# A change to a kernel

A Trainium2 kernel in Tile. Each change is traced through the code before it is run; then its result is given, and at the end why.

## The inputs

From the reference program:

~~~python
D_MODEL = 1024
BATCH = 1
SEQ = 1024
DEPTH = 1
DEC_BATCH = 8
DEC_SEQ = 8
PAST_LEN = 2048
PAGE_SIZE = 128
N_HEADS = 8
QK_NOPE = 64
QK_ROPE = 32
V_DIM = 64
Q_LORA = 256
KV_LORA = 256
MLA_WIDTH = N_HEADS * V_DIM
ATTN_SCALE = 1.0 / math.sqrt(QK_NOPE + QK_ROPE)
ROPE_BASE = 10000.0
Q_BLOCK = 128
LRU_WIDTH = 512
LRU_BLOCKS = 8
LRU_BLOCK = LRU_WIDTH // LRU_BLOCKS
CONV_W = 4
LRU_C = 8.0
EPS = 1e-6
IN_WIDTHS = (Q_LORA, KV_LORA, QK_ROPE, MLA_WIDTH, LRU_WIDTH, LRU_WIDTH, D_MODEL, D_MODEL)
IN_COLS = sum(IN_WIDTHS)
kernel_name = 'hybrid_mla_rglru_decode_step'
~~~

The reference program's inputs, by name, type and shape:

~~~text
x_prompt: float32 [1, 1024, 1024]
x_sample: float32 [8, 8, 1024]
c_prompt: float32 [1, 1024]
c_sample: float32 [8, 1024]
cache_ckv: float32 [1, 160, 128, 256]
cache_kpe: float32 [1, 160, 128, 32]
state_conv: float32 [1, 8, 3, 512]
state_lru: float32 [1, 8, 512]
page_table: int32 [8, 16]
ada_w: float32 [1, 1024, 3072]
ada_b: float32 [1, 3072]
norm_w: float32 [1, 1024]
w_in: float32 [1, 1024, 4128]
q_norm_w: float32 [1, 256]
kv_norm_w: float32 [1, 256]
w_uq: float32 [1, 256, 8, 96]
w_uk: float32 [1, 256, 8, 64]
w_uv: float32 [1, 256, 8, 64]
conv_w: float32 [1, 4, 512]
conv_b: float32 [1, 512]
lru_wa: float32 [1, 8, 64, 64]
lru_ba: float32 [1, 512]
lru_wx: float32 [1, 8, 64, 64]
lru_bx: float32 [1, 512]
lru_lambda: float32 [1, 512]
w_oa: float32 [1, 512, 1024]
w_ob: float32 [1, 512, 1024]
w_out: float32 [1, 1024, 1024]
final_norm_w: float32 [1024]
~~~

## The kernel

This version passes the check below. Parts that the changes do not touch are left out, as marked.

~~~python
import math
from contextlib import ExitStack
import concourse.bass as bass
import concourse.tile as tile
from concourse import bass_utils, mybir
from concourse._compat import with_exitstack
from concourse.masks import make_identity
F32 = mybir.dt.float32
F32R = mybir.dt.float32r
BF16 = mybir.dt.bfloat16
I32 = mybir.dt.int32
AF = mybir.ActivationFunctionType
OP = mybir.AluOpType
AX = mybir.AxisListType
PSUM = bass.MemoryType.PSUM
P = 128
D = 1024
NP = 1024
NB, NT = 8, 8
NS = NB * NT
N = NP + NS
KC = D // P
H = 8
PAGES = 16
EPS = 1e-6
SCALE = 1.0 / math.sqrt(96.0)
NEG = -1e30
GRP = [(0, 364), (364, 362), (726, 362)]
NU = 3 + NP + NB * 11
NC = NU - 3
CGRP = [(0, 372), (372, 370), (742, 370)]
V_BSH, V_BSC, V_NW, V_QW, V_CW, V_CB, V_BA, V_BX, V_LAM, V_H0, V_ST = 0, 8, 16, 24, 26, 42, 46, 50, 54, 58, 90
V_ALL = V_ST + 4 * 24
C_SEL, C_SELP, C_SELS, C_SUB, C_ALL = 0, 16, 144, 208, 209
@with_exitstack
def trunk_step(ctx: ExitStack, tc: tile.TileContext, a, o):
    nc = tc.nc
    V, S, G, T = nc.vector, nc.scalar, nc.gpsimd, nc.tensor
    PACE = 7.1
    def f(ap):
        return ap.bitcast(F32)
    def split(hi, lo, src):
        S.copy(hi, src)
        V.tensor_tensor(lo, src, f(hi), OP.subtract)
    clk = [0.0]
    def cost(out):
        return max(0.03, 4.18e-4 * math.prod(out.shape[1:]))
    def mm(out, lhs, rhs, start, stop):
        clk[0] += cost(out)
        T.matmul(out, lhs, rhs, start=start, stop=stop)
    def tp(out, x, eye):
        clk[0] += cost(out)
        T.transpose(out, x, eye)
    def mm4(out, lhs, rhs, start, stop, beside=1):
        clk[0] += 4 * cost(out) / beside
        T.matmul(out, lhs, rhs, start=start, stop=stop)
    def mm3(out, lhs, rhs, start, stop):
        clk[0] += 3 * cost(out)
        T.matmul(out, lhs[0], rhs[0], start=start, stop=False)
        T.matmul(out, lhs[0], rhs[1], start=False, stop=False)
        T.matmul(out, lhs[1], rhs[0], start=False, stop=stop)
    def pool(stack, name, bufs=1, **kw):
        return stack.enter_context(tc.tile_pool(name=name, bufs=bufs, reuse_waits="tile", **kw))
    const = pool(ctx, "const")
    state = pool(ctx, "state", 4)
    dram = ctx.enter_context(tc.tile_pool(name="dram", bufs=1, space=bass.MemoryType.DRAM))
    g_dram = dram.tile([20, P, N], F32, name="g_dram")
    vec = const.tile([P, V_ALL], F32, name="vec")
    cst = const.tile([P, C_ALL], F32, name="cst")
    sgs = const.tile([P, D], F32, name="sgs")
# ... lines 71 to 74 left out
    ident = const.tile([P, P], F32, name="ident")
    make_identity(nc, ident)
    ident_b = const.tile([P, P], BF16, name="ident_b")
    V.tensor_copy(ident_b, ident)
    ident_r = const.tile([P, P], F32R, name="ident_r")
    V.tensor_copy(ident_r, ident)
    mneg = const.tile([P, P], BF16, name="mneg")
    V.memset(mneg, 0.0)
    G.affine_select(mneg, mneg, pattern=[[-1, P]], compare_op=OP.is_ge, fill=NEG, base=0, channel_multiplier=1)
    nhalf = const.tile([P, 1], F32, name="nhalf")
    V.memset(nhalf, -0.5)
    epst = const.tile([P, 1], F32, name="epst")
    V.memset(epst, EPS)
    ats = const.tile([P, 4, NS], F32, name="ats")
    def rms_pow(out, ss, width, tmp):
        n = out.shape[0]
        G.tensor_scalar(tmp, ss, 1.0 / width, EPS, OP.mult, OP.add)
        G.tensor_tensor(out, tmp, nhalf[:n], OP.pow)
    w_u0 = [state.tile([P, KC, P], F32R, name=f"wu{x}", tag="L") for x in "hl"]
    L = {c: state.tile([P, NU], F32, name=f"L{c}", tag="L") for c in (2, 3)}
    with ExitStack() as px_:
        hp = pool(px_, "hp", side="right")
        rk = hp.tile([P, 9, 64], F32, name="rk")
        kvw = hp.tile([P, 256], F32, name="kvw")
        sc = hp.tile([P, KC, 32], F32, name="sc")
        hs = hp.tile([P, KC, NS], F32, name="hs")
        wp_ctx = ExitStack()
        wp = pool(wp_ctx, "wp", 2, side="right")
        hh = [hp.tile([P, N], F32R, name=f"hh{k}") for k in range(KC)]
        hl = [hp.tile([P, N], F32R, name=f"hl{k}") for k in range(KC)]
        def weights(src, halves=(0, 1), w=None):
            w = w or [wp.tile([P, KC, P], F32R, name=f"w{x}") for x in ("hi", "lo")]
            for j in halves:
                raw = wp.tile([P, 512], F32, name="wraw", bufs=3)
                raw = raw.rearrange("p (k j) -> p k j", k=KC // 2)
                nc.sync.dma_start(raw, src[:, 4 * j:4 * j + 4])
                split(w[0][:, 4 * j:4 * j + 4], w[1][:, 4 * j:4 * j + 4], raw)
            return w
        def u_evac(c, ps, g):
            s, n = GRP[g]
            m = min(n, NP - s)
            S.copy(L[c][:, 3 + s:3 + s + m], ps[:, :m])
            if m < n:
                S.copy(L[c][:, 3 + NP:].rearrange("p (b t) -> p b t", b=NB)[:, :, 3:],
                       ps[:, m:n].rearrange("p (b t) -> p b t", b=NB))
        with ExitStack() as pb, tc.manual_schedule(engines={mybir.EngineType.PE}):
            p1 = pool(pb, "p1", 2)
            pj = pool(pb, "pj1", 4, space=PSUM)
            pt = pool(pb, "pt1", 2, space=PSUM)
            px = pool(pb, "px1", 2, space=PSUM)
            S.activation(sc, cT, AF.Sigmoid)
            V.tensor_tensor(sc, sc, cT, OP.mult)
            lam = vec[:, V_LAM:V_LAM + 4]
            sp = const.tile([P, 8], F32, name="sp")
            sw = const.tile([P, 6, 4], F32, name="sw")
            V.tensor_scalar(sw[:, 0], lam, -1.0, None, OP.mult)
            V.tensor_tensor(sw[:, 1], sw[:, 0], lam, OP.min)
            S.activation(sw[:, 2], sw[:, 1], AF.Exp)
            V.tensor_scalar(sw[:, 3], sw[:, 2], 2.0, None, OP.add)
            V.reciprocal(sw[:, 3], sw[:, 3])
            V.tensor_tensor(sw[:, 3], sw[:, 3], sw[:, 2], OP.mult)
            V.tensor_tensor(sw[:, 4], sw[:, 3], sw[:, 3], OP.mult)
            V.tensor_scalar(sw[:, 5], sw[:, 4], 1.0 / 19, None, OP.mult)
            for n in range(8, 0, -1):
                V.scalar_tensor_tensor(sw[:, 5], sw[:, 5], 1.0 / (2 * n + 1), sw[:, 4], OP.add, OP.mult)
            V.scalar_tensor_tensor(sw[:, 5], sw[:, 5], 1.0, sw[:, 3], OP.add, OP.mult)
# ... lines 141 to 144 left out
            bsc1 = p1.tile([P, 8], F32, name="bsc1", bufs=1)
            V.tensor_scalar(bsc1, vec[:, V_BSC:V_BSC + 8], 1.0, None, OP.add)
            aff = p1.tile([P, KC, 2, 16], F32, name="aff", bufs=1)
            xT = p1.tile([P, KC, N], F32, name="xT", bufs=1)
            def ada_load(k):
                aw = p1.tile([P, KC, 256], F32, name="aw", bufs=3)
                nc.sync.dma_start(aw, a["ada_ss"][k])
                return aw
            def ada_sum(aw):
                ps = px.tile([P, 256], F32, name="pada", tag="px")
                for j in range(KC):
                    t = j % 4
                    T.matmul(ps[32 * t:32 * t + 32, :], sc[:, j, :], aw[:, j, :], start=j < 4, stop=j >= 4)
                sa = p1.tile([P, 256], F32, name="sa")
                S.copy(sa, ps)
                return sa
            def ada_turn(k, sa):
                ps = px.tile([P, 2, 4, 32], F32, name="padt", tag="px")
                for j in range(2):
                    T.transpose(ps[:, j].rearrange("p t c -> p (t c)"), sa[:, j * P:(j + 1) * P], ident)
                s = p1.tile([P, 2, 9], F32, name="ads")
                V.tensor_reduce(s, ps.rearrange("p j t c -> p j c t")[:, :, 0:9, :], AX.X, OP.add)
                V.tensor_scalar(aff[:, k, 0, 0:9], s[:, 0, :], vec[:, V_BSH + k:V_BSH + k + 1], None, OP.add)
                V.tensor_scalar(aff[:, k, 1, 0:9], s[:, 1, :], bsc1[:, k:k + 1], vec[:, V_NW + k:V_NW + k + 1],
                                OP.add, OP.mult)
            xs = {}
            def x_load(i):
                n = P if i < 8 else NS
                if i == 6:
                    xs[6] = p1.tile([P, KC, 256], F32, name="aw", bufs=3).rearrange("p a b -> p (a b)")
                    xs[6], xs[7] = xs[6][:, :D], xs[6][:, D:]
                elif i != 7:
                    xs[i] = p1.tile([P, D], F32, name="x", bufs=6)
                nc.sync.dma_start(xs[i][:n], a["xp"][i * P:(i + 1) * P] if i < 8 else a["xs"])
            def x_norm(i):
                n, x = P if i < 8 else NS, xs[i]
                st = p1.tile([P, 4], F32, name="st", bufs=4)
                S.activation(L[3][:n, :D], x[:n], AF.Square, accum_out=st[:n, 0:1])
                rms_pow(st[:n, 2:3], st[:n, 0:1], D, st[:n, 1:2])
                G.tensor_scalar(L[2][:n, i % 2 * P:i % 2 * P + P], ident[:n], 0.0, st[:n, 2:3], OP.mult, OP.add)
            xps = {}
            def x_turn(i):
                n, x = P if i < 8 else NS, xs[i]
                for j in range(2):
                    ps, tag = ((pt, "pt"), (pj, "pj"), (pj, "pj"))[(2 * i + j) % 3]
                    ps = xps[i, j] = ps.tile([P, 4, P], F32, name="pxt", tag=tag)
                    for k in range(4):
                        T.transpose(ps[:, k, :n], x[:n, (4 * j + k) * P:(4 * j + k + 1) * P], ident[:n, :n])
            def x_scale(i):
                n = P if i < 8 else NS
                ps = px.tile([P, P], F32, name="prr", tag="px")
                T.transpose(ps[:, :n], L[2][:n, i % 2 * P:i % 2 * P + P], ident[:n, :n])
                rr = L[2][:, 2 * P + i % 2 * P:2 * P + i % 2 * P + n]
                S.copy(rr, ps[:, :n])
                for j in range(2):
                    V.tensor_tensor(xT[:, 4 * j:4 * j + 4, i * P:i * P + n], xps[i, j][:, :, :n],
                                    rr.rearrange("p t -> p () t").to_broadcast((P, 4, n)), OP.mult)
            def h_part(k, s, n):
                h = L[2 + k % 2][:, :N]
                m = min(s + n, NP)
                G.tensor_scalar(h[:, s:m], xT[:, k, s:m], aff[:, k, 1, 0:1], aff[:, k, 0, 0:1], OP.mult, OP.add)
                if s + n > NP:
                    h3 = hs[:, k].rearrange("p (b t) -> p b t", b=NB)
                    V.tensor_tensor(h3, xT[:, k, NP:].rearrange("p (b t) -> p b t", b=NB),
                                    aff[:, k, 1, 1:9].rearrange("p b -> p b ()").to_broadcast((P, NB, NT)), OP.mult)
                    V.tensor_tensor(h3, h3, aff[:, k, 0, 1:9].rearrange("p b -> p b ()").to_broadcast((P, NB, NT)),
                                    OP.add)
                    split(hh[k][:, NP:], hl[k][:, NP:], hs[:, k])
                split(hh[k][:, s:m], hl[k][:, s:m], h[:, s:m])
            pu = {}
            def u_part(k, c, g):
                s, n = GRP[g]
                if k == 0:
                    pu[c, g] = (pj if g < 2 else pt).tile([P, 512], F32, name=f"pu{c}{g}", tag="pj" if g < 2 else "pt")
                mm3(pu[c, g][:, :n], [w[:, k, :] for w in u01[c]], [hh[k][:, s:s + n], hl[k][:, s:s + n]],
                    k == 0, k == KC - 1)
            for i in range(8):
                x_load(i)
            for i in range(10):
                if i < 9:
                    x_norm(i)
                    x_turn(i)
                if i > 0:
                    x_scale(i - 1)
                if i == 0:
                    x_load(8)
                if i == 2:
                    aw = ada_load(0)
                if i == 3:
                    u01 = [weights(a["w_in"][c], (0,), (w_u0, None)[c]) for c in range(2)]
                    aw1 = ada_load(1)
                if i == 5:
                    sa = ada_sum(aw)
                if i == 6:
                    ada_turn(0, sa)
            aw = ada_load(2)
            h_part(0, *GRP[0])
            h_part(0, *GRP[1])
            h_part(0, *GRP[2])
            sa = ada_sum(aw1)
            for k in range(KC):
                if 0 < k and k + 2 < KC:
                    aw = ada_load(k + 2)
                if k == 0:
                    for c in range(2):
                        weights(a["w_in"][c], (1,), u01[c])
                if k == 3:
                    w_u2 = weights(a["w_in"][2])
                for g in range(3):
                    for c in range(2):
                        u_part(k, c, g)
                    if k + 1 < KC and g == 0:
                        ada_turn(k + 1, sa)
                        for j in range(3):
                            h_part(k + 1, *GRP[j])
                    if k + 2 < KC and g == 1:
                        sa = ada_sum(aw)
            for c in range(2):
                L[c] = state.tile([P, NU], F32, name=f"L{c}", tag="L")
                for g in range(3):
                    u_evac(c, pu[c, g], g)
        pj = pool(px_, "pj", 3, space=PSUM)
        pc = pool(px_, "pc", 5, space=PSUM)
        def bank(name, dtype=F32, shape=(P, 512)):
            return pc.tile(list(shape), dtype, name=name, tag="pc")
        def project(w, done, groups=GRP, beside=()):
            for g, (s, n) in enumerate(groups):
                ps = pj.tile([P, 512], F32, name="pj", tag="pj")
                for k in range(KC):
                    mm3(ps[:, :n], [x[:, k, :] for x in w], [hh[k][:, s:s + n], hl[k][:, s:s + n]],
                        k == 0, k == KC - 1)
                    if k == KC - 1:
                        done(g, s, n, ps)
                    yield
                next(beside, None)
        def gate_sums(k, q):
            aw = wp.tile([P, 512], F32, name="wraw", bufs=3)
            nc.sync.dma_start(aw.rearrange("p (k j) -> p k j", k=4), a["ada_g"][k, :, 4 * q:4 * q + 4])
            yield
            ps = pj.tile([P, P], F32, name="pada", tag="pj")
            for t in range(4):
                mm(ps[32 * t:32 * t + 32, :], sc[:, 4 * q + t, :], aw[:, P * t:P * t + P], start=True, stop=True)
            to = sgs[:, P * k:P * k + P]
            if q == 0:
                V.tensor_copy(to, ps)
            else:
                V.tensor_tensor(to, to, ps, OP.add)
            if k == 7 and q == 1:
                nc.sync.dma_start(sgs[9:10], a["gate_b"])
        def spill(c):
            def done(g, s, n, ps):
                ev = cc.tile([P, 364], F32, name="ev", bufs=2)
                (S.copy if g == 1 else V.tensor_copy)(ev[:, :n], ps[:, :n])
                nc.sync.dma_start(g_dram[c, :, s:s + n], ev[:, :n])
            return done
        def gate_lru(c):
            def done(g, s, n, ps):
                U = L[c]
                sg = cc.tile([P, 364], F32, name="ev", bufs=2)
                S.activation(sg[:, :n], ps[:, :n], AF.Tanh, scale=0.5)
                V.scalar_tensor_tensor(sg[:, :n], sg[:, :n], 1.0, ps[:, :n], OP.add, OP.mult)
                m = min(n, NP - s)
                V.scalar_tensor_tensor(U[:, s:s + m], sg[:, :m], 0.5, U[:, s:s + m], OP.mult, OP.mult)
                if m < n:
                    V.scalar_tensor_tensor(U[:, NP:N].rearrange("p (b t) -> p b t", b=NB),
                                           sg[:, m:n].rearrange("p (b t) -> p b t", b=NB), 0.5,
                                           U[:, NP + 3:NU].rearrange("p (b t) -> p b t", b=NB)[:, :, :8],
                                           OP.mult, OP.mult)
            return done
        tiles = [(c, lambda g, s, n, ps, c=c: u_evac(c, ps, g)) for c in (2, 3)]
# ... lines 315 to 317 left out
        def dense():
            w[0] = w_u2
            def beside(n):
                w[n + 1] = weights(a["w_in"][tiles[n + 1][0] if n + 1 < len(tiles) else 8])
                m = n - 2
                sums = gate_sums(m // 2, m % 2) if 0 <= m < 16 else iter(())
                next(sums, None)
                yield
                next(sums, None)
                yield
            for n, (_, done) in enumerate(tiles):
                yield from project(w[n], done, GRP, beside(n))
        dense_ = dense()
        STEP = 0.46
        def fill(us):
            n = math.ceil(us / STEP)
            for _ in range(n):
                next(dense_, None)
        with ExitStack() as pd:
            cc = pool(pd, "cc", side="right")
            smask = cc.tile([P, NB, 64], BF16, name="smask")
            nc.gpsimd.dma_start(smask, a["smask"])
            isel = cc.tile([P, P], BF16, name="isel")
            V.memset(isel, 0.0)
            V.tensor_copy(isel[0:64, 0:64], ident[0:64, 0:64])
            nc.sync.dma_start(rk, a["ropek"])
            nc.sync.dma_start(kvw, a["kvw"].to_broadcast((P, 256)))
            pt = cc.tile([P, NB], I32, name="pt")
            nc.sync.dma_start(pt, a["pt"])
            idx = cc.tile([P, 5, NB], I32, name="idx")
            V.tensor_scalar(idx[:, 4, :], pt, 8.0, cst[:, C_SUB:C_SUB + 1], OP.mult, OP.add)
            for j in range(4):
                V.tensor_scalar(idx[:, j, :], idx[:, 4, :], 4.0, float(j), OP.mult, OP.add)
            cnew = cc.tile([NS, 512], F32R, name="cnew")
            knew = cc.tile([NS, 64], F32R, name="knew")
            ctn = cc.tile([P, 2, 2, NS], F32R, name="ctn")
            ktn = cc.tile([P, NS], F32R, name="ktn")
            V.memset(f(ktn[64:128]), 0.0)
            qa = cc.tile([P, 2, H, NS], F32, name="qa")
            qr = cc.tile([P, H, NS], F32, name="qr")
            ol = cc.tile([P, 2, H, NS], F32, name="ol")
            kpn = []
            def kv_finish(i, m, ps, tmp_pool, ck_pool):
                tk = slice(i * P, i * P + m)
                sq = tmp_pool.tile([P, 256], F32, name="kvsq")
                st = tmp_pool.tile([P, 4], F32, name="kst", bufs=2)
                S.activation(sq[:m], ps[:m, :256], AF.Square, accum_out=st[:m, 0:1])
                rms_pow(st[:m, 2:3], st[:m, 0:1], 256, st[:m, 1:2])
                ck = ck_pool.tile([P, 256], F32, name="ck", bufs=1 if i == 7 else 2)
                kn = kpn[i // 4][:, i % 4, :] if i < 8 else tmp_pool.tile([P, 64], F32, name="kn")
                V.scalar_tensor_tensor(ck[:m], ps[:m, :256], st[:m, 2:3], kvw[:m], OP.mult, OP.mult)
                kp = tmp_pool.tile([P, 64], F32, name="kp", bufs=2)
# ... lines 370 to 378 left out
            def sample_queries(kq):
                ps = bank("pkvq")
                raws = {}
                for j in range(3):
                    raws[j] = kq.tile([P, 544], F32, name="kqr", bufs=3)
                    nc.sync.dma_start(raws[j], a["w_kvq"][j])
                yield 5.0
                for k in range(KC):
                    for j in range(k + 2, k + 3 if 0 < k < KC - 2 else 0):
                        raws[j] = kq.tile([P, 544], F32, name="kqr", bufs=3)
# ... lines 389 to 393 left out
                for q in range(2):
                    wq.append(kq.tile([P, 4, 2, P], F32, name=f"wq{q}"))
                    nc.sync.dma_start(wq[q], a["w_uq"][4 * q:4 * q + 4].rearrange("h p j c -> p h j c"))
                for j in range(2):
                    wk.append(kq.tile([64, H, P], F32, name=f"wk{j}"))
# ... lines 399 to 402 left out
                ql_ = kq.tile([NS, 256], F32, name="ql_")
                sq = kq.tile([P, 256], F32, name="kvsq")
                st = kq.tile([P, 4], F32, name="kst", bufs=2)
                S.copy(ql_, ps[NS:, :256])
                S.activation(sq[:NS], ql_, AF.Square, accum_out=st[:NS, 0:1])
                rms_pow(st[:NS, 2:3], st[:NS, 0:1], 256, st[:NS, 1:2])
                V.tensor_scalar(sq[:NS], ql_, st[:NS, 2:3], None, OP.mult)
                yield 7.0
                pt_ = bank("pkt", F32, (P, 2, P))
                for j in range(2):
                    tp(pt_[:, j, :NS], ck[:NS, j * P:(j + 1) * P], ident[:NS, :NS])
                split(ctn[:, 0], ctn[:, 1], pt_[:, 0:2, :NS])
                pk = bank("pkn", F32R, (P, P))
# ... lines 416 to 418 left out
                qln = kq.tile([P, 2, NS], F32, name="qln")
                for j in range(2):
                    tp(pt_[:, j, :NS], sq[:NS, j * P:(j + 1) * P], ident[:NS, :NS])
                    V.tensor_scalar(qln[:, j], pt_[:, j, :NS], vec[:, V_QW + j:V_QW + j + 1], None, OP.mult)
                yield 3.0
# ... lines 424 to 429 left out
                t1 = kq.tile([P, 2, 4, 32], F32, name="qt1")
                qt = kq.tile([P, 4, P], F32, name="qt")
# ... lines 432 to 437 left out
                qn = kq.tile([64, 2, 4, NS], F32, name="qn")
                ps = bank("pqa", F32, (P, 4, 2, NS))
                for h in range(4):
                    tp(ps[:, h].rearrange("p q t -> p (q t)"), qt[:, h, :], ident)
                ps = ps.rearrange("p h q t -> p q h t")
                S.copy(qn, ps[0:64])
# ... lines 444 to 452 left out
            def recurrence(p2):
                for c in range(4):
                    U = L[c]
# ... lines 456 to 459 left out
                    cv = p2.tile([P, 9, 3], F32, name="cv", bufs=2)
# ... lines 461 to 464 left out
                    uc = p2.tile([P, NU], F32, name="uc", bufs=2)
# ... lines 466 to 469 left out
                    for q in range(2):
                        raw = p2.tile([P, P], F32, name="gwr", bufs=2)
                        nc.sync.dma_start(raw, a["gate_w"][q, c])
                        w = [p2.tile([P, P], F32R, name=f"gw{x}", bufs=4) for x in "hl"]
# ... lines 474 to 476 left out
                    r = p2.tile([P, NU], F32, name="r")
                    gi = p2.tile([P, NU], F32, name="gi")
                    for s, n in CGRP:
                        uh = p2.tile([P, 372], F32R, name="uh", bufs=2)
                        ul = p2.tile([P, 372], F32R, name="ul", bufs=2)
# ... lines 482 to 490 left out
                    G.tensor_tensor(b, b, uc[:, :NC], OP.mult)
                    S.activation(uc[:, :NC], aa, AF.Square)
                    V.scalar_tensor_tensor(th, uc[:, :NC], 1.0, th, OP.add, OP.mult)
                    S.activation(th, th, AF.Sqrt)
# ... lines 495 to 498 left out
                    lo_ = p2.tile([P, 9], F32, name="lo", bufs=2)
# ... lines 500 to 503 left out
            def interleave(*streams):
                at, live = [0.0] * len(streams), list(streams)
                while any(live):
                    for i, x in enumerate(live):
                        if x and at[i] <= clk[0]:
                            wait = next(x, None)
                            if wait is None:
# ... lines 511 to 517 left out
            with ExitStack() as pq:
                kq = pool(pq, "kq")
                p2 = pool(pq, "p2")
                interleave(recurrence(p2), sample_queries(kq))
            with ExitStack() as pq:
                p4 = pool(pq, "p4")
                qp = [p4.tile([P, 2, 2, H, NT], F32R, name=f"qp{i}") for i in range(2)]
                for x in qp:
# ... lines 526 to 529 left out
                KEY = (0, 2, 1, 3)
# ... lines 531 to 533 left out
                def fetch(b, j):
                    if j == 0:
                        qab = p4.tile([P, 2, 2, H, NT], F32R, name="qab", bufs=2)
# ... lines 537 to 542 left out
                        kr = p4.tile([P, 16, 32], F32, name="kr", bufs=2)
                        nc.gpsimd.indirect_dma_start(kr.rearrange("p k r -> p (k r)"), None, kpe_rows,
                                                     bass.IndirectOffsetOnAxis(ap=idx[:, 4, b:b + 1], axis=0))
                        batch[b] = (qab, qpb, kr, p4.tile([64, 32], F32, name="sst", bufs=2), [])
# ... lines 547 to 549 left out
                    raw = p4.tile([P, 4, 256], F32, name="raw", bufs=2)
                    nc.gpsimd.indirect_dma_start(raw.rearrange("p k r -> p (k r)"), None, ckv_rows,
                                                 bass.IndirectOffsetOnAxis(ap=idx[:, j, b:b + 1], axis=0))
                    nat = p4.tile([P, 2, 4, 256], F32R, name="nat", bufs=2)
                    G.tensor_scalar(nat[:, 0], raw, 1.0, 0.0, OP.mult, OP.add)
                    V.tensor_tensor(nat[:, 1], raw, f(nat[:, 0]), OP.subtract)
                    kn = p4.tile([P, 4, 2, 32], F32R, name="skn", bufs=2)
                    split(kn[:, :, 0, :], kn[:, :, 1, :], kr[:, 4 * j:4 * j + 4])
                    return nat, kn
                def turn_keys(j, got):
# ... lines 560 to 563 left out
                    for i in range(2):
                        for r in range(2):
# ... lines 566 to 568 left out
                            t_ = p4.tile([P, 512], F32R, name="tt", bufs=6)
# ... lines 570 to 574 left out
                    kt_ = p4.tile([P, 256], F32R, name="skt", bufs=2)
                    S.copy(kt_, f(pt_).rearrange("p a b -> p (a b)"))
                    return tt, kt_
                def attend(b, j, got, turned):
# ... lines 579 to 590 left out
                    tmp = p4.tile([64, 512], F32, name="stmp")
                    S.copy(tmp[:, :n], ps[64:128, :n])
                    pr = p4.tile([64, 512], F32, name="spr", bufs=2)
                    V.tensor_tensor_reduce(pr[:, :n], ps[0:64, :n], tmp[:, :n], 1.0, NEG, OP.add, OP.max,
                                           accum_out=st[:, j:j + 1])
                    V.tensor_scalar(st[:, 16 + j:17 + j], st[:, j:j + 1], -SCALE, None, OP.mult)
                    S.activation(pr[:, :n], pr[:, :n], AF.Exp, bias=st[:, 16 + j:17 + j], scale=SCALE,
                                 accum_out=st[:, 8 + j:9 + j])
                    yield 3.0
                    m = P if j < 4 else NS
                    pt_ = bank("ptp", F32, (P, 4, 64))
                    for k in range(nt):
                        tp(pt_[:m, k, :], pr[:, k * P:k * P + m], ident[:64, :64])
                    pT = p4.tile([P, 4, P], F32R, name="spt", bufs=2)
                    split(pT[:m, :nt, :64], pT[:m, :nt, 64:], pt_[:m, :nt])
# ... lines 606 to 611 left out
                    t1 = p4.tile([64, 256], F32, name="so1")
                    S.copy(t1, po[64:128, :256])
                    oj = p4.tile([64, 256], F32, name="soj", bufs=6)
# ... lines 615 to 625 left out
                    acc = p4.tile([64, 256], F32, name="sacc")
# ... lines 627 to 631 left out
                    for i in range(2):
                        tp(pt_[:, i, :], acc[:, i * P:i * P + P], ident[:64, :64])
                    for i in range(2):
                        V.tensor_copy(bt(ol[:, i], b), pt_[:, i, :].rearrange("p (h t) -> p h t", h=H))
                def sample_attention():
# ... lines 637 to 640 left out
                    def advance():
                        for x in live:
                            if x[0] <= clk[0]:
                                wait = next(x[1], None)
                                if wait is None:
                                    live.remove(x)
                                else:
                                    x[0] = clk[0] + wait
                                return True
                        return False
                    for n, (b, j) in enumerate(todo):
# ... lines 652 to 660 left out
                        advance()
                        while clk[0] < begun + (PACE if j < 4 else PACE / 2) or len(live) > 2:
                            if not advance():
                                yield
# ... lines 665 to 671 left out
            with ExitStack() as pq:
                p5 = pool(pq, "p5")
                ols = [p5.tile([P, 2, H, NS], F32R, name=f"ols{x}") for x in "hl"]
                split(ols[0], ols[1], ol)
                wvs = []
                for q in range(2):
                    raw = p5.tile([P, 2, 256], F32, name="swvr", bufs=2)
                    nc.sync.dma_start(raw, a["w_uv"][q])
                    wvs.append([p5.tile([P, 2, 256], F32R, name=f"swv{x}{q}") for x in "hl"])
# ... lines 681 to 694 left out
        slab_ctx = ExitStack()
        slab = pool(slab_ctx, "slab")
        ct = [[slab.tile([P, N], F32R, name=f"ct{x}{j}", tag="lat", bufs=8) for x in "hl"] for j in range(2)]
        ql = [[slab.tile([P, N], F32R, name=f"ql{x}{j}", tag="lat", bufs=8) for x in "hl"] for j in range(2)]
        csr = slab.tile([P, NP], F32, name="csr")
        sq1 = slab.tile([P, NP], F32, name="sq1", tag="keys", bufs=2)
        keys = [slab.tile([P, 2, N], F32R, name=f"keys{i}", tag="keys", bufs=2)[:, :, :NP] for i in range(2)]
        qbuf, qs, wq, wv, cks, k0 = [], {}, {}, {}, {}, []
        HALF = [(0, 512), (512, 512)]
        def load_split(src, shape, name):
            n = math.prod(shape)
            raw = slab.tile([P, 512], F32, name=name + "r", tag="wr")
            nc.sync.dma_start(raw[:, :n], src)
            hi = slab.tile([P] + shape, F32R, name=name + "h")
            lo = slab.tile([P] + shape, F32R, name=name + "l")
            split(hi.rearrange("p a b -> p (a b)"), lo.rearrange("p a b -> p (a b)"), raw[:, :n])
            return hi, lo
        def make_keys(pr, acc):
            w = load_split(a["w_uk"][pr], [2, P], "wk")
            for g in range(2):
                tk = slice(g * 512, g * 512 + 512)
                ps = acc("pk")
                for j in range(2):
                    mm3(ps, [x[:, j, :] for x in w], (ct[j][0][:, tk], ct[j][1][:, tk]), j == 0, j == 1)
                for e in range(2):
                    kt = keys[(2 * pr + e) % 3]
                    split(kt[0:64, 0, tk], kt[0:64, 1, tk], ps[64 * e:64 * e + 64, :])
                yield
        def make_query(h, tmp, acc):
            w = wq.pop(h) if h in wq else load_split(a["w_uq"][h], [2, P], "wq")
            for g, (s, n) in enumerate(HALF):
# ... lines 726 to 729 left out
                t = tmp.tile([P, 512], F32, name="qt", bufs=2)
                V.tensor_tensor(t, ps, csr[:, s:s + n], OP.mult)
                if h == 0 and g < 1:
                    split(q[:, 0], q[:, 1], t)
                else:
# ... lines 735 to 737 left out
        def latent_turn(i, acc):
            tk = slice(i * P, i * P + P)
            pt_ = acc("pkt")
            for j in range(2):
                T.transpose(pt_[:, j * P:j * P + P], cks[i][:, j * P:(j + 1) * P], ident)
            for j in range(2):
                split(ct[j][0][:, tk], ct[j][1][:, tk], pt_[:, j * P:j * P + P])
        def rotary_keys(g, acc):
            tk = slice(g * 512, g * 512 + 512)
            ps = acc("kT")
            for q in range(4):
                T.transpose(ps[:64, q * P:(q + 1) * P], kpn[g][:, q, :], ident)
            split(keys[0][64:128, 0, tk], keys[0][64:128, 1, tk], ps[:64])
        with ExitStack() as pq:
            sqs = {(j, g): (csr if j == 0 else sq1)[:, s:s + n] for g, (s, n) in enumerate(HALF) for j in range(2)}
            def q_latent(j):
                def done(g, s, n, ps):
                    qw = vec[:, V_QW + j:V_QW + j + 1]
                    S.activation(ql[j][0][:, s:s + n], ps[:, :n], AF.Copy, scale=qw)
                    V.scalar_tensor_tensor(ql[j][1][:, s:s + n], ps[:, :n], qw, f(ql[j][0][:, s:s + n]),
                                           OP.mult, OP.subtract)
                    S.activation(sqs[j, g], ps, AF.Square)
                return done
            ws = [w[len(tiles)], weights(a["w_in"][9])]
            pkv = pool(pq, "pkv")
            wkv = []
            def kv_weights(k, tmp, raw):
                nc.sync.dma_start(raw, a["w_kvq"][k, :, 256:])
                w = [tmp.tile([P, 288], F32R, name=f"kv{x}{k}") for x in "hl"]
                split(w[0], w[1], raw)
                wkv.append(w)
            for k in range(KC - 1):
                kv_weights(k, pkv, wp.tile([P, 512], F32, name="wraw", bufs=3)[:, :288])
# ... lines 771 to 773 left out
            wp_ctx.close()
            p6 = pool(pq, "p6")
            kpn += [x.tile([P, 4, 64], F32, name=f"kpn{i}") for i, x in enumerate((p6, slab))]
            ones = p6.tile([P, P], F32, name="ones")
            V.memset(ones, 1.0)
            kv_weights(KC - 1, p6, p6.tile([P, 288], F32, name="kvr"))
            def query_tables(g):
                s, n = HALF[g]
                ps = bank("qss")
                G.tensor_tensor(sqs[0, g], sqs[0, g], sqs[1, g], OP.add)
                T.matmul(ps, ones, sqs[0, g], start=True, stop=True)
                rq = p6.tile([P, 512], F32, name="rq")
                S.activation(rq, ps, AF.Sqrt, bias=epst, scale=1.0 / 256)
                V.reciprocal(rq, rq)
                rt = p6.tile([P, 512], F32, name="rt")
                nc.sync.dma_start(rt, a["ropeq"][:, s:s + n])
                V.scalar_tensor_tensor(csr[:, s:s + n], rt, SCALE, rq, OP.mult, OP.mult)
            k0[:] = [make_keys(0, lambda name: k0[1](name)), bank]
            for i in range(8):
# ... lines 793 to 807 left out
                if i == 6:
                    next(k0[0])
    attn_pool = pool(ctx, "attn", 4, side="right")
    at = [attn_pool.tile([P, N], F32, name=f"at{j}", tag="at") for j in range(4)]
    for j in range(4):
        G.tensor_copy(at[j][:, NP:], ats[:, j])
    with ExitStack() as pc:
        p3 = pool(pc, "p3")
        ps_j = pc.enter_context(tc.tile_pool(name="ps_j", bufs=2, space=PSUM))
        ps_t = pc.enter_context(tc.tile_pool(name="ps_t", bufs=2, space=PSUM))
        ps_s = pc.enter_context(tc.tile_pool(name="ps_s", bufs=2, space=PSUM))
        keys.append(p3.tile([P, 2, NP], F32R, name="keys2"))
        qbuf += [p3.tile([P, 2, 512], F32R, name=f"q{i}") for i in range(3)]
        diag = [p3.tile([P, 2, 256], F32R, name=f"diag{i}") for i in range(2)]
        start = [0]
        def acc(name):
            start[0] += 1
            if start[0] < 10 and start[0] % 2 == 0:
                return ps_t.tile([P, 512], F32, name=name, tag="tr")
            return ps_j.tile([P, 512], F32, name=name, tag="pj")
        vals = {}
        def make_value(q, i):
# ... lines 830 to 836 left out
            v = p3.tile([P, 2, 2, P], F32R, name="v", bufs=10)
# ... lines 838 to 842 left out
        def scores(h, qb):
# ... lines 844 to 849 left out
            ps = ps_s.tile([P, 2, 512], F32, name="sc", tag="sc")
# ... lines 851 to 856 left out
            mx = p3.tile([P, 4], F32, name="mx", bufs=6)
            V.tensor_reduce(mx[:, 1:2], ps[:, :nch, :used], AX.XY, OP.max, negate=True)
            pr = p3.tile([P, 512 * nch], F32, name=f"pr{nch}", bufs=4)
            S.activation(pr[:, :w].rearrange("p (a b) -> p a b", a=nch), ps[:, :nch, :used], AF.Exp,
                         bias=mx[:, 1:2], accum_out=mx[:, 2:3])
            V.reciprocal(mx[:, 3:4], mx[:, 2:3])
            G.tensor_scalar(pr[:, :w], pr[:, :w], mx[:, 3:4], 0.0, OP.mult, OP.add)
            probs[h, qb] = pr
        turned = {}
        def turn(h, g, j):
            pT = [p3.tile([P, 2, 256], F32R, name=f"pt{x}", bufs=6) for x in "hl"]
            pr = [probs[h, 2 * g + i] for i in range(2)]
            ps = ps_t.tile([P, 2, 2, P], F32, name="ptr", tag="tr")
            for k in range(2):
                for i in range(2):
                    if not (j == g and k == 1 and i == 0):
                        kc = 2 * j + k
                        T.transpose(ps[:, k, i, :], pr[i][:, kc * P:(kc + 1) * P], ident)
            if j < g:
                split(pT[0], pT[1], ps.rearrange("p k i q -> p k (i q)"))
# ... lines 877 to 881 left out
        def weigh(h, g):
            e = h % 2
            po = ps_j.tile([P, 512], F32, name="po", tag="pj")
            dg = diag[units.index((h, g)) % 2]
            for k in range(2 * g + 2):
# ... lines 887 to 889 left out
                T.matmul(po[:, :256], st, mv[1], start=False, stop=k == 2 * g + 1)
                if k % 2 and k < 2 * g + 1:
                    yield
            hr, lr = (slice(0, 64), slice(64, 128)) if e == 0 else (slice(64, 128), slice(0, 64))
            tmp = p3.tile([P, 256], F32, name="at_", bufs=1)
# ... lines 895 to 897 left out
        def values(q, ks):
            for k in ks:
                make_value(q, k)
                yield
        def side(h, g):
            r = []
            if h + 1 < H and g == 0:
                side.q = make_query(h + 1, p3, acc)
                side.k = make_keys((h + 1) // 2, acc)
            if h + 1 < H:
                if g == 0 or g == (2 if h + 2 < H else 1):
                    r.append(side.q)
                if h % 2 and g < 2:
                    r.append(side.k)
            if (h == 0 or h == 4) and g < 3:
                r += [values(h // 4, [2 * g + 2]), values(h // 4, [2 * g + 3])]
            if h == 3 and g == 3:
                r += [values(1, [0]), values(1, [1])]
            return r
        units = [(h, g if h + 1 < H else 3 - g) for h in range(H) for g in range(4)]
        def score(n, i):
            if n < len(units):
                h, g = units[n]
                scores(h, 2 * g + i)
            yield
        if True:
# ... lines 924 to 950 left out
            for _ in prev:
                pass
    pm = pool(ctx, "pm", side="right")
    part = [pm.tile([P, NP + 2 * NS], F32, name=f"part{c}", tag=f"mg{c}") for c in range(KC)]
    merged, msample = {}, {}
    lru = [[slab.tile([P, N], F32R, name=f"lru{x}{j}", tag="lat", bufs=8) for x in "hl"] for j in range(4)]
    for j in range(4):
        for s, n in GRP:
            split(*[x[:, s:s + n] for x in (*lru[j], L[j])])
    wo = {}
    def out_weights(k, hi, lo):
        wo[k] = (hi, lo)
        for j in range(2):
            js = slice(512 * j, 512 * j + 512)
            raw = slab.tile([P, 512], F32, name="oraw", tag=("wvh", "wr", "wvl")[(2 * k + j) % 3 if k > 3 else 0])
            nc.sync.dma_start(raw, a["w_out"][k * P:(k + 1) * P, js])
            split(hi[:, js], lo[:, js], raw)
            yield
    with ExitStack() as pe, tc.manual_schedule(engines={mybir.EngineType.PE}):
        py = pool(pe, "py", 2)
        ps_y = pool(pe, "ps_y", 8, space=PSUM)
        att = [slab.tile([P, 2, N], F32R, name=f"att{j}", tag="keys", bufs=2) for j in range(2)]
        att += [py.tile([P, 2, N], F32R, name=f"att{j}", bufs=1) for j in (2, 3)]
        att = [(x[:, 0], x[:, 1]) for x in att]
        def branch(src, c, xs, g_at):
            raw = slab.tile([P, 512], F32, name="yraw", tag=("wr", "wvl")[c % 2]).rearrange("p (k j) -> p k j", k=4)
            nc.sync.dma_start(raw, src[c])
            w = state.tile([P, 2, 4, P], F32R, name="yw", tag="L")
            split(w[:, 0], w[:, 1], raw)
            sg = state.tile([P, N], F32, name="sg", tag="L")
            nc.sync.dma_start(sg, g_dram[g_at + c])
            S.activation(sg, sg, AF.Tanh, scale=0.5)
            for g, (s, n) in enumerate(GRP):
                ps = ps_y.tile([P, 512], F32, name="py", tag="py")
                for k in range(4):
                    mm3(ps[:, :n], (w[:, 0, k, :], w[:, 1, k, :]), [x[:, s:s + n] for x in xs[k]], k == 0, k == 3)
                yield slice(s, s + n), n, ps, sg
        def gate_a(j):
            for s, n in GRP:
                ga = py.tile([P, 364], F32, name="ga")
                nc.sync.dma_start(ga[:, :n], g_dram[j, :, s:s + n])
                gs = py.tile([P, 364], F32, name="gs")
                S.activation(gs[:, :n], ga[:, :n], AF.Tanh, scale=0.5)
                V.scalar_tensor_tensor(ga[:, :n], gs[:, :n], 1.0, ga[:, :n], OP.add, OP.mult)
                V.scalar_tensor_tensor(at[j][:, s:s + n], ga[:, :n], 0.5, at[j][:, s:s + n], OP.mult, OP.mult)
            split(att[j][0], att[j][1], at[j])
# ... lines 997 to 1001 left out
        HALF_ = [slice(0, 512), slice(512, 1024)]
        gate = [slab.tile([P, D], F32, name="gate", tag="csr"), attn_pool.tile([P, N], F32, name="gate_s", tag="at")]
        sg_ = []
        def gate_split():
            sg_[:] = [attn_pool.tile([P, N], F32R, name=f"sg{x}", tag="at") for x in "hl"]
            sel = attn_pool.tile([P, N], F32R, name="sel", tag="at")[:, :C_SUB]
            V.tensor_copy(sel, cst[:, :C_SUB])
            split(sg_[0][:, :D], sg_[1][:, :D], sgs)
            sg_.append(sel)
        def gates():
            for j, c0 in enumerate((C_SELP, C_SELS)):
                for js in HALF_:
                    ps = ps_y.tile([P, 512], F32, name="pgb", tag="py")
                    m = P if j == 0 else NS
                    for i in range(2):
                        mm(ps[:m], sg_[2][:, c0:c0 + m], sg_[i][:, js], i == 0, i == 1)
                    S.copy(gate[j][:m, js], ps[:m])
        for c in range(KC):
# ... lines 1020 to 1023 left out
            if c % 2 == 0:
                ow = out_weights(c // 2, *[slab.tile([P, N], F32R, name=f"wo{x}{c // 2}", tag="lat", bufs=8)[:, :D]
# ... lines 1026 to 1028 left out
            for tk, n, ps, sg in branch(a["w_oa"], c, att, 4):
                t = py.tile([P, 364], F32, name="yt", bufs=3)
# ... lines 1031 to 1033 left out
            mg = pm.tile([P, NP + 2 * NS], F32R, name=f"mgh{c}", tag=f"mg{c}")
            merged[c] = [mg[:, :NP], pm.tile([P, NP], F32R, name=f"mgl{c}")]
# ... lines 1036 to 1044 left out
    with ExitStack() as pe, tc.manual_schedule(engines={mybir.EngineType.PE}):
        po_ = pool(pe, "po")
        ps_o = pool(pe, "ps_out", 8, space=PSUM)
        for k in range(4, 6):
            w = slab.tile([P, 2, N], F32R, name=f"wo{k}", tag="keys", bufs=2)
            for _ in out_weights(k, w[:, 0, :D], w[:, 1, :D]):
                pass
        for k in range(6, 8):
            for _ in out_weights(k, *[po_.tile([P, D], F32R, name=f"wo{x}{k}") for x in "hl"]):
                pass
        gain = po_.tile([P, D], F32, name="gain")
        nc.sync.dma_start(gain, a["gain"].to_broadcast((P, D)))
        def out_tiles(tiles, cuts, last=False):
            size = {i: P if i < 8 else NS for i in tiles}
            xs = {}
            for i in tiles:
                xs[i] = attn_pool.tile([P, N], F32, name="xo", tag="at")
                nc.sync.dma_start(xs[i][:size[i], :D], a["xp"][i * P:(i + 1) * P] if i < 8 else a["xs"])
            ps = {(i, js.start): ps_o.tile([P, 512], F32, name="pout", tag="po") for i in tiles for js in cuts}
            order = [(k, i, js) for k in range(KC) for i in tiles for js in cuts]
# ... lines 1065 to 1075 left out
            for i in tiles:
                m, x = size[i], xs[i]
                st = const.tile([P, 8], F32, name="ost", bufs=2)
                for c, js in enumerate(cuts):
                    n = js.stop - js.start
                    t = state.tile([P, 512], F32, name="ot", tag="L")
# ... lines 1082 to 1086 left out
                    V.tensor_tensor(x[:m, js], x[:m, js], t[:m, :n], OP.add)
                    S.activation(t[:m, :n], x[:m, js], AF.Square, accum_out=st[:m, 4 + c:5 + c])
                    if last:
                        G.tensor_tensor(x[:m, js], x[:m, js], gain[:m, js], OP.mult)
# ... lines 1091 to 1105 left out
_OUTS = {"y": (N, D), "ckv": (N, 256), "kpe": (N, 32), "conv": (P, 4, 9, 3), "lru": (P, 4, 9)}
def _layout(i):
    import numpy as np
    c = np.ascontiguousarray
    i = {k: np.asarray(v) for k, v in i.items()}
    r = {"xp": c(i["x_prompt"][0]), "xs": c(i["x_sample"].reshape(NS, D)),
         "cache_ckv": c(i["cache_ckv"][0]), "cache_kpe": c(i["cache_kpe"][0])}
    cT = np.zeros((P, KC, 32), np.float32)
    cT[:, :, 0:1] = i["c_prompt"].reshape(1, KC, P).transpose(2, 1, 0)
    cT[:, :, 1:9] = i["c_sample"].reshape(NB, KC, P).transpose(2, 1, 0)
    r["cT"] = cT
    r["pt"] = c(np.repeat(i["page_table"].T, 8, axis=0))
    per = lambda v: v.reshape(-1, P).T
    vec = np.zeros((P, V_ALL), np.float32)
# ... lines 1120 to 1123 left out
    for at, name in ((V_CB, "conv_b"), (V_BA, "lru_ba"), (V_BX, "lru_bx"), (V_LAM, "lru_lambda")):
# ... lines 1125 to 1133 left out
    r["kvw"] = c(i["kv_norm_w"])
    w_in = i["w_in"][0]
    order = np.r_[1056:1568, 1568:2080, 0:256, 544:1056, 2080:3104, 3104:4128]
    r["w_in"] = c(w_in[:, order].reshape(KC, P, 30, P).transpose(2, 1, 0, 3))
    swap = np.r_[16:32, 0:16]
    r["w_kvq"] = c(w_in[:, :544].reshape(KC, P, 544))
    uq = i["w_uq"][0]
    uq = np.concatenate([uq, uq[:, :, 64 + swap]], 2).reshape(2, P, H, P)
# ... lines 1142 to 1156 left out
    pos = np.r_[np.arange(NP), 2048 + np.tile(np.arange(NT), NB)].astype(np.float32)
# ... lines 1158 to 1182 left out
def kernel(**inputs):
# ... lines 1184 to 1187 left out
    a = {k: nc.dram_tensor(k, v.shape, mybir.dt.from_np(v.dtype), kind="ExternalInput").ap() for k, v in arrays.items()}
    o = {k: nc.dram_tensor("out_" + k, v, F32, kind="ExternalOutput").ap() for k, v in _OUTS.items()}
# ... lines 1190 to 1202 left out
~~~

## The check

Each version is built for the chip and then run in the instruction-level simulator with its race detector on. The run must end, and the outputs must be finite and agree with the reference within bounds. A version can fail by a data race, a semaphore race, a deadlock, NaN or inf, wrong values, a read of memory that it has not written, or a refusal by the build. The simulator fills memory that was never written with NaN and refuses most reads of bytes that still belong to an earlier tile. Tile gives a tile its slot at its first write; tiles of one tag take their slots in the order in which the code first writes them, while other ready work may be reordered; a deadlock over slots is found when the kernel is built. The race detector takes semaphore waits and drains, with what follows from them, as order. Queue order serves between TensorE's matmuls and transposes, except in the row-tile case below; on another engine it does not order a compute instruction's write after an earlier compute instruction's read, whatever the distance. It also counts as data races, when nothing orders them, two engines on one PSUM bank and 32-partition quadrant, reads included; two matmuls from different row tiles of one tiling mode into one bank and quadrant; and two Pool instructions in which different Q7 cores both read or both write the same 16 partitions, the cores being counted from each operand's start partition. A wait on an engine's compute instruction covers its earlier compute instructions. Most reads of SBUF or PSUM bytes last written under another tensor's name are refused, padding included.

## Change 1, to the kernel above

~~~diff
--- before.py
+++ after.py
@@ -119,7 +119,7 @@
                        ps[:, m:n].rearrange("p (b t) -> p b t", b=NB))
         with ExitStack() as pb, tc.manual_schedule(engines={mybir.EngineType.PE}):
             p1 = pool(pb, "p1", 2)
-            pj = pool(pb, "pj1", 4, space=PSUM)
+            pj = pool(pb, "pj1", 2, space=PSUM)
             pt = pool(pb, "pt1", 2, space=PSUM)
             px = pool(pb, "px1", 2, space=PSUM)
             S.activation(sc, cT, AF.Sigmoid)
@@ -174,27 +174,33 @@
                     xs[6] = p1.tile([P, KC, 256], F32, name="aw", bufs=3).rearrange("p a b -> p (a b)")
                     xs[6], xs[7] = xs[6][:, :D], xs[6][:, D:]
                 elif i != 7:
-                    xs[i] = p1.tile([P, D], F32, name="x", bufs=6)
+                    xs[i] = p1.tile([P, D], F32, name="x", bufs=5)
                 nc.sync.dma_start(xs[i][:n], a["xp"][i * P:(i + 1) * P] if i < 8 else a["xs"])
             def x_norm(i):
                 n, x = P if i < 8 else NS, xs[i]
                 st = p1.tile([P, 4], F32, name="st", bufs=4)
-                S.activation(L[3][:n, :D], x[:n], AF.Square, accum_out=st[:n, 0:1])
+                if i < 8:
+                    sq = xT[:, :, i * P:i * P + P]
+                    S.activation(sq, x.rearrange("p (k t) -> p k t", k=KC), AF.Square, accum_out=st[:, 0:1])
+                else:
+                    sq = p1.tile([P, D], F32, name="x", bufs=5)
+                    S.activation(sq[:n], x[:n], AF.Square, accum_out=st[:n, 0:1])
                 rms_pow(st[:n, 2:3], st[:n, 0:1], D, st[:n, 1:2])
-                G.tensor_scalar(L[2][:n, i % 2 * P:i % 2 * P + P], ident[:n], 0.0, st[:n, 2:3], OP.mult, OP.add)
-            xps = {}
+                rb[i] = p1.tile([P, P], F32, name="rb")
+                G.tensor_scalar(rb[i][:n], ident[:n], 0.0, st[:n, 2:3], OP.mult, OP.add)
+            xps, rb = {}, {}
             def x_turn(i):
                 n, x = P if i < 8 else NS, xs[i]
                 for j in range(2):
-                    ps, tag = ((pt, "pt"), (pj, "pj"), (pj, "pj"))[(2 * i + j) % 3]
+                    ps, tag = (pt, "pt") if i > 6 or i % 2 else (pj, "pj1")
                     ps = xps[i, j] = ps.tile([P, 4, P], F32, name="pxt", tag=tag)
                     for k in range(4):
                         T.transpose(ps[:, k, :n], x[:n, (4 * j + k) * P:(4 * j + k + 1) * P], ident[:n, :n])
             def x_scale(i):
                 n = P if i < 8 else NS
                 ps = px.tile([P, P], F32, name="prr", tag="px")
-                T.transpose(ps[:, :n], L[2][:n, i % 2 * P:i % 2 * P + P], ident[:n, :n])
-                rr = L[2][:, 2 * P + i % 2 * P:2 * P + i % 2 * P + n]
+                T.transpose(ps[:, :n], rb[i][:n], ident[:n, :n])
+                rr = p1.tile([P, P], F32, name="rr")[:, :n]
                 S.copy(rr, ps[:, :n])
                 for j in range(2):
                     V.tensor_tensor(xT[:, 4 * j:4 * j + 4, i * P:i * P + n], xps[i, j][:, :, :n],
@@ -215,44 +221,72 @@
             def u_part(k, c, g):
                 s, n = GRP[g]
                 if k == 0:
-                    pu[c, g] = (pj if g < 2 else pt).tile([P, 512], F32, name=f"pu{c}{g}", tag="pj" if g < 2 else "pt")
+                    pu[c, g] = (pj if g < 2 else pt).tile([P, 512], F32, name=f"pu{c}{g}", tag=("pj0", "pj1", "pt")[g])
                 mm3(pu[c, g][:, :n], [w[:, k, :] for w in u01[c]], [hh[k][:, s:s + n], hl[k][:, s:s + n]],
                     k == 0, k == KC - 1)
-            for i in range(8):
+            for i in range(3):
                 x_load(i)
-            for i in range(10):
-                if i < 9:
+            aw = ada_load(0)
+            u01 = [weights(a["w_in"][c], (0,), (w_u0, None)[c]) for c in range(2)]
+            x_load(3)
+            x_load(4)
+            def x_step(i):
+                if i < 8:
                     x_norm(i)
                     x_turn(i)
                 if i > 0:
                     x_scale(i - 1)
-                if i == 0:
-                    x_load(8)
-                if i == 2:
-                    aw = ada_load(0)
-                if i == 3:
-                    u01 = [weights(a["w_in"][c], (0,), (w_u0, None)[c]) for c in range(2)]
-                    aw1 = ada_load(1)
-                if i == 5:
-                    sa = ada_sum(aw)
-                if i == 6:
-                    ada_turn(0, sa)
-            aw = ada_load(2)
+            def u_parts(k, g):
+                for c in range(2):
+                    u_part(k, c, g)
+            x_step(0)
+            x_load(5)
+            aw1 = ada_load(1)
+            x_step(1)
+            for i in range(6, 9):
+                x_load(i)
+            x_step(2)
+            sa = ada_sum(aw)
+            aw2 = ada_load(2)
+            x_step(3)
+            ada_turn(0, sa)
             h_part(0, *GRP[0])
+            x_step(4)
+            u_parts(0, 0)
+            x_step(5)
+            x_step(6)
             h_part(0, *GRP[1])
+            sa = ada_sum(aw1)
+            x_step(7)
+            u_parts(0, 1)
+            ada_turn(1, sa)
+            h_part(1, *GRP[0])
+            h_part(1, *GRP[1])
+            x_norm(8)
+            x_scale(7)
+            u_parts(1, 0)
+            x_turn(8)
+            x_scale(8)
             h_part(0, *GRP[2])
-            sa = ada_sum(aw1)
-            for k in range(KC):
-                if 0 < k and k + 2 < KC:
+            u_parts(1, 1)
+            h_part(1, *GRP[2])
+            for c in range(2):
+                weights(a["w_in"][c], (1,), u01[c])
+            sa = ada_sum(aw2)
+            u_parts(0, 2)
+            ada_turn(2, sa)
+            for j in range(3):
+                h_part(2, *GRP[j])
+            aw = ada_load(3)
+            u_parts(1, 2)
+            sa = ada_sum(aw)
+            for k in range(2, KC):
+                if k + 2 < KC:
                     aw = ada_load(k + 2)
-                if k == 0:
-                    for c in range(2):
-                        weights(a["w_in"][c], (1,), u01[c])
                 if k == 3:
                     w_u2 = weights(a["w_in"][2])
                 for g in range(3):
-                    for c in range(2):
-                        u_part(k, c, g)
+                    u_parts(k, g)
                     if k + 1 < KC and g == 0:
                         ada_turn(k + 1, sa)
                         for j in range(3):
~~~

### Trace

1. The diff in order:
   - Pool `pj1` goes from 4 to 2 buffers.
   - Tag `x` goes from 6 to 5 slots.
   - `x_norm` sends its Square output to `xT` columns for i<8, or to an extra `x` tile for i=8. The scaled diagonal goes to a new tile `rb[i]`.
   - `x_turn` picks tag `pt` for odd i and i>6, else `pj1`.
   - `x_scale` reads `rb[i]` and puts `rr` in a new tile.
   - `u_part` uses tags `pj0`, `pj1`, `pt` for g=0,1,2.
   - The driver loop is unrolled: loads, `x_step`, `ada_*`, `h_part` and `u_parts` change order, and the main loop starts at k=2.

2. PSUM space. Pool `pj` now carries two tags with 2 buffers each, so 4 banks. `pt` has 2 and `px` has 2. The total is 8 banks of 8, and each `[P, 4, P]` or `[P, 512]` F32 tile is 2 KiB, one bank.

3. PSUM slots of `pj1` and `pt`, with PE kept in program order. Could a tile need a slot whose release comes later on PE?
   - Tiles 0, 2, 4, 6 take both `pj1` slots; tiles 1, 3, 5, 7, 8 take both `pt` slots.
   - `x_turn(2)` runs in `x_step(2)`; its slots are released by `x_scale(0)` in `x_step(1)`. The same gap holds at 4 and 6 (`x_scale(4)` in `x_step(5)`), and at 7 (`x_scale(5)` in `x_step(6)`).
   - `x_turn(8)` needs tile 7's slots: `x_scale(7)` is written two lines before it.
   - `u_parts(0, 1)` opens two `pj1` tiles after `x_step(7)`, which holds `x_scale(6)`.
   - `u_parts(0, 2)` opens `pt` after `x_scale(8)`.
   - `u_parts(0, 0)` opens `pj0`, which nothing else uses.

   Every release stands earlier on the page than the tile that needs it.

4. Tag `px` serves `pada`, `padt` and `prr`. Each is evacuated by S or V right after its PE work, and none is held across another PE step, so two slots rotate freely.

5. SBUF slots of tag `x`, 5 of them. Tiles 0 to 4 fill them. `x_load(5)` follows `x_step(0)`, whose `x_norm(0)` and `x_turn(0)` are x0's only readers. `x_load(8)` is the seventh tile and follows `x_step(1)`, which finishes x1. `sq` in `x_norm(8)` is the eighth and needs x2, done in `x_step(2)`. Tiles 6 and 7 live in an `aw` slot.

6. Tag `aw`, 3 slots. The order is aw0, aw1, xs6/xs7, aw2, aw3. aw2 needs aw0's slot, and `sa = ada_sum(aw)` stands directly before `aw2 = ada_load(2)`. aw3 needs aw1, summed after `x_step(6)`. On the sync queue, x8 waits for x1's readers, and aw2 waits for `ada_sum(aw)`, whose inputs are all queued ahead. There is no cycle.

7. Tags `rb` and `rr`, 2 slots each. `rb[i]` is written in `x_norm(i)` while `rb[i-1]` is still unread; it needs `rb[i-2]`, read by `x_scale(i-2)` in step i-1. At the end, `rb[8]` needs `rb[6]`, read in `x_step(7)`, and `rb[7]` is live beside it. `rr` is copied by S and then read by V within the same call. Space: 4096 bytes fewer for `x`, 2 x 512 for each of `rb` and `rr`, so 2048 bytes saved.

8. Square into `xT`. The output `xT[:, :, i * P:i * P + P]` is [128, 8, 128] and the input `x.rearrange("p (k t) -> p k t", k=KC)` has the same shape, also for the slices xs6 and xs7. ScalarE may write SBUF, and per the ScalarE activation tables page of the Trainium skill the accumulator output sums fp32 results along the free dimension. Does anything read those squares as x? `x_scale(i)` overwrites exactly these columns for all 8 chunks in its two `j` trips. That is an S write followed by a V write to one tile, an order Tile inserts. The question becomes whether an `h_part` comes before that overwrite.

9. `h_part` ranges:
   - `GRP[0]` is columns 0 to 363, tiles 0 to 2. It is called after `x_step(3)`, which holds `x_scale(2)`.
   - `GRP[1]` is 364 to 725, tiles 2 to 5. It is called after `x_step(6)`, which holds `x_scale(5)`.
   - `GRP[2]` is 726 to 1087, tiles 5 to 8. It is called after `x_scale(8)`, for both k=0 and k=1.

   Columns 1024 and up get no square; `x_scale(8)` writes them. No square reaches `h_part`.

10. Operands of the matmuls, by hand. `u_parts(0,0)` has `h_part(0, GRP[0])` before it, and (0,1) has `h_part(0, GRP[1])`. (1,0) and (1,1) follow the two `h_part(1, ...)` calls after `ada_turn(1, sa)`. (0,2) follows `h_part(0, GRP[2])`, and (1,2) follows `h_part(1, GRP[2])`. Each bank meets k=0 first, then k=1, then the loop 2 to 7, so `k == 0` starts every group and `k == KC - 1` stops it. Each of the six groups has its own bank, so no start flag clears another group's written bits. Weight chunks 0 to 3 come from the first half; the second half is written before the loop, so before k=4.

11. The `sa` chain. `ada_turn(0)` uses the sum of aw0, `ada_turn(1)` aw1, `ada_turn(2)` aw2. Then `aw = ada_load(3)` and its sum precede the loop. At k=2, `ada_load(4)` runs, `ada_turn(3, sa)` uses sum 3 at g=0, and sum 4 is made at g=1. At k=5 load 7 runs; at k=6 turn 7 uses sum 7; k=7 does neither. `h_part(2, ...)` follows `ada_turn(2)`, before its use at k=2. Indices agree.

12. Tag `L`, 4 slots. The first writes are now the two `w_u0` tiles, then L[2] through `h_part(0)`, then L[3] through `h_part(1)`. L[0] and L[1] come after the last `u_part` and take the two slots freed by `w_u0`. Does dropping the squares from L[3] and the diagonal from L[2] leave unwritten bytes? `h_part` writes columns 0 to 1023 of each, which covers the removed writes; the halo writes in `recurrence` are left out and untouched.

13. The 64-row tile 8. `rb[8][:n]` and `rr[:, :n]` are written before being read over the same ranges. The row tile starts at partition 0. The `pt` banks pass to `pu` only after V's reads of them, so PE also waits there.

14. New names: `rb` and `xps` are bound before any call, and `pj` and `pt` are rebound only after this block. `clk` receives the same set of `mm3` costs, so later interleaving is unchanged.

15. The riskiest new access is the square scratch in `xT`, closed by `x_scale(i)` overwriting it before each `h_part` range that needs it. The slot orders also close. The forecast is that the version passes; the remaining doubt is the scheduler's reordering outside PE.

Verdict before the run: it passes the check (chance of passing: 87 in 100).

### Result

The version passed the check.

## Why change 1 passed

A near version deadlocked:

~~~text
DeadlockException: Deadlock detected!
Tile pxt_356 (needed by I-357, InstMatmult from kernel.py::198) is waiting for a slot of tag 'pt' of pool 'pt1' (bufs=2); all of that tag's slots are held by pxt_334, pxt_339.
Tile rb_398 (needed by I-399, InstTensorScalarPtr from kernel.py::190) is waiting for a slot of tag 'rb' (without tag= or offset=, a tile's tag is its name) of pool 'p1' (bufs=2); all of that tag's slots are held by rb_332, rb_354.
Tile aw_531 (needed by I-532, InstDMACopy from kernel.py::151) is waiting for a slot of tag 'aw' (without tag= or offset=, a tile's tag is its name) of pool 'p1' (bufs=3); all of that tag's slots are held by aw_202, aw_226, aw_264.
[cut]
~~~

From that version to this one:

~~~diff
--- before.py
+++ after.py
@@ -193,5 +193,5 @@
                 n, x = P if i < 8 else NS, xs[i]
                 for j in range(2):
-                    ps, tag = (pt, "pt") if i > 5 or i % 2 else (pj, "pj1")
+                    ps, tag = (pt, "pt") if i > 6 or i % 2 else (pj, "pj1")
                     ps = xps[i, j] = ps.tile([P, 4, P], F32, name="pxt", tag=tag)
                     for k in range(4):
@@ -232,5 +232,5 @@
             x_load(4)
             def x_step(i):
-                if i < 9:
+                if i < 8:
                     x_norm(i)
                     x_turn(i)
@@ -258,12 +258,14 @@
             h_part(0, *GRP[1])
             sa = ada_sum(aw1)
+            x_step(7)
             u_parts(0, 1)
-            x_step(7)
             ada_turn(1, sa)
             h_part(1, *GRP[0])
             h_part(1, *GRP[1])
-            x_step(8)
+            x_norm(8)
+            x_scale(7)
             u_parts(1, 0)
-            x_step(9)
+            x_turn(8)
+            x_scale(8)
             h_part(0, *GRP[2])
             u_parts(1, 1)
~~~

It holds because every PSUM slot taken by `x_turn` is either fresh or released by an `x_scale` written earlier. Under `tc.manual_schedule(engines={mybir.EngineType.PE})` PE keeps code order, and a slot is free only after the `x_scale` that reads it, which itself needs a PE transpose (`prr`). That rule comes from the code.

The easiest place to break was tile 6. In the near version `i > 5 or i % 2` gave it tag `pt`, whose two slots tile 5 still held. `x_step(6)` runs `x_turn(6)` before `x_scale(5)`, so PE stopped on a slot that only a later PE step could free. The message names it: `pxt_356` waits while `pxt_334` and `pxt_339` hold `pt`. The `rb` wait is likely `rb[7]` behind `rb[5]` and `rb[6]`, and the `aw` wait likely the fourth `ada_load`; both follow from the stopped PE.

Now `i > 6 or i % 2` sends tile 6 to `pj1`, freed by `x_scale(4)` in `x_step(5)`. Two orders keep the rest right. `x_step(7)` precedes `u_parts(0, 1)`, so `x_scale(6)` frees `pj1`. `x_scale(7)` precedes `x_turn(8)`; the near version's `x_step(8)` had these reversed, which by the code would stop PE too (not run alone).

On a chip. No chip run of this version is shown, and a pass in the simulator leaves that open.

The trace in hindsight. Step 3 decided it: it pairs tile 6 with `x_scale(4)` in `x_step(5)`, tile 8 with `x_scale(7)`, and `u_parts(0, 1)` with `x_scale(6)`. The near version lacked all three, though the third matters only once tile 6 takes `pj1`. Recounted: 8 PSUM banks; 4096 bytes less for `x` against 2048 for `rb` and `rr`; the `h_part` ranges cover tiles 0 to 2, 2 to 5 and 5 to 8. Step 15 left open "the scheduler's reordering outside PE"; the pass settles that for build and simulator. Step 12 points to left-out halo writes, but its conclusion needs only the printed `h_part` columns.

To carry over. When PE is kept in code order and transposes are moved between PSUM tags, check for each new tile that the step freeing its slot, if it needs PE work itself, is written before the tile's first write.
